# A change to a kernel

A Trainium2 kernel in raw Bass for eight cores. Each change is traced through the code before it is run; then its result is given, and at the end why.

## The inputs

From the reference program:

~~~python
D_MODEL = 1024
BATCH = 4
SEQ = 4096
DEPTH = 1
CTX_LEN = 256
GRID_W = 64
CONV_WIDTH = D_MODEL
CONV_K = 3
RET_HEADS = 8
RET_DV = D_MODEL // RET_HEADS
RET_DK = RET_DV // 2
RET_QK_WIDTH = RET_HEADS * RET_DK
RET_V_WIDTH = RET_HEADS * RET_DV
CHUNK = 128
ROPE_BASE = 10000.0
EPS = 1e-6
IN_WIDTHS = (CONV_WIDTH, CONV_WIDTH, CONV_WIDTH, CONV_WIDTH,
             RET_QK_WIDTH, RET_QK_WIDTH, RET_V_WIDTH, RET_V_WIDTH, D_MODEL, D_MODEL)
SPLIT_POINTS = tuple(int(s) for s in np.cumsum(IN_WIDTHS)[:-1])
IN_WIDTH = int(sum(IN_WIDTHS))
kernel_name = "hybrid_conv_retention_dit_block"
def setup_inputs(seed: int = 0) -> dict:
    key = jax.random.key(seed)
    ks = jax.random.split(key, 20)
    f32 = jnp.float32
    nrm = lambda k, shape, s: jax.random.normal(k, shape, f32) * s
    base_gamma = 1.0 - 2.0 ** (-5.0 - np.arange(RET_HEADS, dtype=np.float32))
    base_logit = jnp.asarray(np.log(base_gamma / (1.0 - base_gamma)), f32)
    decay_logit = base_logit[None, None, :] + nrm(ks[10], (DEPTH, 2, RET_HEADS), 0.1)
    return {
        "x": nrm(ks[0], (BATCH, SEQ, D_MODEL), 1.0),
        "c": nrm(ks[1], (BATCH, D_MODEL), 1.0),
        "ctx": nrm(ks[2], (BATCH, CTX_LEN, D_MODEL), 1.0),
        "c_ctx": nrm(ks[3], (D_MODEL,), 1.0),
        "norm_w": 1.0 + nrm(ks[4], (DEPTH, D_MODEL), 0.02),
        "ada_w": nrm(ks[5], (DEPTH, D_MODEL, 3 * D_MODEL), 0.5 * D_MODEL ** -0.5),
        "ada_b": nrm(ks[6], (DEPTH, 3 * D_MODEL), 0.02),
        "w_in": nrm(ks[7], (DEPTH, D_MODEL, IN_WIDTH), D_MODEL ** -0.5),
        "conv_w": nrm(ks[8], (DEPTH, CONV_K, CONV_WIDTH), CONV_K ** -0.5),
        "conv_b": nrm(ks[9], (DEPTH, CONV_WIDTH), 0.02),
        "decay_logit": decay_logit,
        "gn_w": 1.0 + nrm(ks[11], (DEPTH, RET_V_WIDTH), 0.02),
        "w_a": nrm(ks[12], (DEPTH, CONV_WIDTH, D_MODEL), CONV_WIDTH ** -0.5),
        "w_b": nrm(ks[13], (DEPTH, RET_V_WIDTH, D_MODEL), RET_V_WIDTH ** -0.5),
        "w_out": nrm(ks[14], (DEPTH, D_MODEL, D_MODEL), D_MODEL ** -0.5),
        "final_norm_w": 1.0 + nrm(ks[15], (D_MODEL,), 0.02),
    }
~~~

## The kernel

This version passes the check below. Parts that the changes do not touch are left out, as marked.

~~~python
import contextlib
import numpy as np
import concourse.bass as bass
import concourse.mybir as mybir
from concourse.bass_utils import run_bass_kernel_spmd
F32 = mybir.dt.float32
BF16 = mybir.dt.bfloat16
AF = mybir.ActivationFunctionType
ALU = mybir.AluOpType
D = 1024
SEQ = 4096
HALF = 2048
NCH = 16
EPS = 1e-6
H = 8
O_H, O_BG, O_CG, O_ZA, O_Q, O_K, O_V, O_ZB, O_GA, O_GB = 0, 1024, 2048, 3072, 4096, 4608, 5120, 6144, 7168, 8192
PAIR = [(16 + 2 * p, 17 + 2 * p) for p in range(8)] + [(0, 1)] + [(2 * p, 2 * p + 1) for p in range(7, -1, -1)]
CTX, OWN = 8, 9
def is_ctx(idx):
    return idx == CTX
XC_SLOT = [s % 8 for s in range(16)] + [0, 1] + [2 * (p % 2) + c for p in range(7, -1, -1) for c in range(2)]
XC_PREV = [max([t for t in range(s) if XC_SLOT[t] == XC_SLOT[s]], default=None) for s in range(34)]
XC_LANDED = [16 * XC_SLOT[:s + 1].count(XC_SLOT[s]) for s in range(34)]
ROPE_SLOT = {16 + c: c % 6 for c in range(16)}
for _i, _n in enumerate(n for p in range(7, -1, -1) for n in (2 * p + 1, 2 * p)):
    ROPE_SLOT[_n] = (16 + _i) % 6
ROPE_ORDER = [n for p in range(8) for n in PAIR[p]] + [n for i in range(OWN, OWN + 8) for n in PAIR[i]]
ROPE_PREV, ROPE_LANDED = {}, {}
for _i, _n in enumerate(ROPE_ORDER):
    _same = [m for m in ROPE_ORDER[:_i] if ROPE_SLOT[m] == ROPE_SLOT[_n]]
    ROPE_PREV[_n] = _same[-1] if _same else None
    ROPE_LANDED[_n] = 16 * (len(_same) + 1)
QROPE_LANDED = [16 * ([ROPE_SLOT[m] for m in ROPE_ORDER].count((n + 2) % 3) + n // 3 + 1) for n in range(NCH)]
# ... lines 34 to 42 stand in the diff
        tb = nb - 1
# ... lines 44 to 50 stand in the diff
    plan[4] = [("gb", 0, 2), None, ("gb", 0, 3), None, None, None]
    plan[5][0:2] = [None, None]
    early = {0: [("zb", 0, 2), ("zb", 0, 3), ("zb", 0, 4)], 1: [("zb", 0, 5), ("zb", 0, 6), None],
             2: [("zb", 0, 7), ("gb", 0, 0), None], 3: [("gb", 0, 1), None, None]}
    ring = (5, 3, 4)
    used = [0]
    def bank():
        used[0] += 1
        return ring[(used[0] - 1) % 3]
# ... lines 60 to 69 stand in the diff
            g = [x + (bank(),) if x else None for x in plan[n]]
            fill[n] = [[g[0]], [g[1]], [], [g[2], g[3]], [g[4], g[5]]] if n < NCH - 2 else [[g[0], g[1]], [g[2]], [], [g[3]], [g[4], g[5]]]
        fill[n] = [[g for g in place if g] for place in fill[n]]
    late = [x for n in range(16, 21) for x in plan[n] if x]
    late = [x + (((5, 0) if i < 8 else (3, 0, 5, 4))[i % (2 if i < 8 else 4)],) for i, x in enumerate(late)]
# ... lines 75 to 81 stand in the diff
MIX_AT = {g: i + 1 for i, g in enumerate(MIX)}
OUT_AFTER = {}
for _tb in range(4):
    _end = max(i for i, (t, _) in enumerate(MIX) if t == _tb) + 2
    OUT_AFTER[min(_end, 31)] = _tb
SEMAPHORES = (
    "consts dpn adaf0 adaf1 adaf2 adaf3 wk wq wv wzb wgb wb gate_w wo_w fnw_row gate_row out_a out_b tr0 tr1 tr2 tr3 "
    "xc0 xc1 xc2 xc3 xc4 xc5 xc6 xc7 rope0 rope1 rope2 rope3 rope4 rope5 "
    "slab0 slab1 slab2 slab3 xn0 xn1 xn2 xn3 xn4 xn5 "
    "vec_t mod_mm tok_t okey g_mm ksum_mm ck cv kvc gst k_mm v_mm kv_mm kt_mm q_mm qt_mm sc_mm ret_mm zb_mm gb_mm wb_mm "
    "hcg_mm halo_mm bgza_mm gate_mm ga_mm wa_mm out_mm "
    "tab_a cast_a sq xs aff_a ksum gtmp ck_sb cv_sb F0 v_sb stf kT_sb qdT_a Fst norm sz sig h_sb hh cv0 sza sg esq "
    "tab_d cast_d mod aff_d okey_cs okey_r xmTh gT R0 key_cs key_r R q_cs q_r Fadd PT bn bna var8 mean8 rT b1 mix_b "
    "cgh_z cgh cgh_h c1 conv t1 scR gate wo_s td res y "
    "ms rs kfo gT0 kfc stb kfb qfb Fmul rstd nmr A mix e_part e_ms e_rs"
).split()
def build_program():
    nc = bass.Bass("TRN2", target_bir_lowering=False, dynamic_dma_scratch_size=8192)
    def din(name, shape):
        return nc.dram_tensor(name, list(shape), F32, kind="ExternalInput").ap()
    x_d = din("x", (SEQ, D))
    ctx_d = din("ctx", (256, D))
    vecs_d = din("vecs", (11, D))
    ada_d = din("ada_w", (6, 128, 4096))
    wk_d = din("w_k", (128, 4096))
    wq_d = din("w_q", (128, 4096))
    wv_d = din("w_v", (128, 8192))
    wzb_d = din("w_zb", (128, 8192))
    wgb_d = din("w_gb", (128, 8192))
    wb_d = din("w_b", (128, 8192))
    wo_d = din("w_out", (2, 128, 4096))
    wA_d = din("w_conv", (4, 4, 128, 2048))
    wM_d = din("w_mix", (4, 2, 128, 2048))
    dl_d = din("dl", (1, 16))
    fnw_d = din("fnw", (1, D))
    ident_d = din("ident", (128, 128))
    dpn_d = din("dpn", (128, 512))
    pidx_d = din("pidx", (128, 22))
    rope_d = din("rope", (32, 128, 128))
    out_d = nc.dram_tensor("out", [HALF, D], F32, kind="ExternalOutput").ap()
    es = contextlib.ExitStack()
    with es:
        S = {name: es.enter_context(nc.semaphore(name)) for name in SEMAPHORES}
        PS = [es.enter_context(nc.psum_tensor(f"P{i}", [128, 512], F32)) for i in range(8)]
        def pf(i):
            return PS[i][:, :]
        def pb(i):
            return PS[i][:, :].bitcast(BF16)
        ROPE = 3584
        TMP = ROPE + 3 * 512
        QDT = TMP + 16384
        XMT = TMP + 18432
# ... lines 134 to 139 left out
        WB = WZB + 16384
        WGB = WB + 16384
        EX = WGB + 16384
        END = EX + 8192
        assert END <= 215 * 1024
        REG = []
        for nm, lo, hi in (("cm", 0, TMP), ("tm", TMP, XMT), ("xmt", XMT, VB), ("vb", VB, KT), ("kz", KT, ST), ("st", ST, WQ), ("wt", WQ, EX), ("ex", EX, END)):
            REG.append((lo, hi, es.enter_context(nc.sbuf_tensor(nm, [128, (hi - lo) // 2], BF16))))
        def at(off, shape, dt):
            esz = 2 if dt == BF16 else 4
            n = int(np.prod(shape[1:]))
            lo, hi, mem = next(r for r in REG if r[0] <= off < r[1])
            assert off % 4 == 0 and off + n * esz <= hi, (off, shape)
            ap = mem[:, (off - lo) // 2:(off - lo + n * esz) // 2]
            if dt != BF16:
                ap = ap.bitcast(dt)
            if len(shape) == 3:
                ap = ap.rearrange("p (a b) -> p a b", a=shape[1])
            elif len(shape) == 4:
                ap = ap.rearrange("p (a b c) -> p a b c", a=shape[1], b=shape[2])
            return ap
# ... lines 161 to 194 left out
        ropet = [at(ROPE + i * 512 if i < 3 else QDT + (i - 2) * 512, [128, 128], F32) for i in range(6)]
        kdeco = at(QDT, [128, 16, 8], F32)
        qdT = [at(QDT, [128, 8, 128], BF16), at(EX, [128, 8, 128], BF16)]
        MT = at(TMP, [128, 2, 4, 128], F32)
        RF = at(TMP + 4096, [128, 8, 128], F32)
        kc = at(TMP + 8192, [128, 8, 64], BF16)
        ks = at(TMP + 9216, [128, 8, 64], BF16)
        k_rb = [at(TMP + 10240 + i * 1024 if i < 2 else EX + 6144 + (i - 2) * 1024, [128, 8, 64], BF16) for i in range(4)]
        kfb = [at(TMP + 12288 + i * 2048, [128, 8, 128], BF16) for i in range(2)]
        PT = at(EX + 2048, [128, 2, 4, 128], BF16)
        q_rb = at(TMP + 10240, [128, 8, 64], BF16)
        qfb = at(TMP + 12288, [128, 8, 128], BF16)
        qf_1 = at(EX + 4096, [128, 8, 128], BF16)
        q_r1 = at(EX + 7168, [128, 8, 64], BF16)
        retn = at(TMP + 14336, [128, 1024], BF16)
        xm = [at(XMT + b * 8192, [128, 8, 512], BF16) for b in range(4)]
        vb = at(VB, [128, 16, 1024], BF16)
        kT = at(KT, [128, 16, 4, 128], BF16)
        sig = [at((EX + 4096, EX + 6144, KT, KT + 2048)[i], [128, 512], F32) for i in range(4)]
        sz = at(SZ, [128, 8, 512], F32)
        st = at(ST, [128, 16, 1024], BF16)
        mb = at(ST, [128, 4, 4096], BF16)
        wq = at(WQ, [128, 8, 512], BF16)
        wzb = at(WZB, [128, 8, 1024], BF16)
        wb = at(WB, [128, 8, 1024], BF16)
        wgb = at(WGB, [128, 8, 1024], BF16)
        wv = at(WB, [128, 8, 1024], BF16)
        wk = at(WGB, [128, 8, 512], BF16)
        xs4 = [at(WGB + 8192 + i * 2048, [128, 1024], BF16) for i in range(4)]
        xc = [at((SZ if i < 4 else WZB - 16384) + i * 4096, [128, 1024], F32) for i in range(8)]
        xso = [at(VB + i * 2048, [128, 1024], BF16) for i in range(16)]
        kfo = [at(KT + i * 1024, [128, 512], BF16) for i in range(16)]
        adaf = [at(o, [128, 4096], F32) for o in (ST, ST + 16384, WB, WZB)]
        adas = [at(KT + (i % 2) * 8192, [128, 8, 512], BF16) for i in range(4)] + [at(WB + i * 8192, [128, 8, 512], BF16) for i in range(2)]
        gT = at(ST, [128, 8, 576], BF16)
        ksum = at(ST + 9216, [128, 512], F32)
        gtmp = [at(ST + 11264 + i * 2048, [128, 512], F32) for i in range(2)]
        vtmp = [at(ST + 16384 + i * 2048, [128, 1024], BF16) for i in range(2)]
        vrow = at(WQ, [128, 1024], F32)
        dpn = at(WQ + 4096, [128, 512], F32)
        marg = at(WQ, [128, 8, 128], F32)
        diag = at(WQ + 6144, [128, 128], F32)
        dlb = at(WQ + 6656, [128, 16], F32)
        tmp16 = at(WQ + 6912, [128, 16], F32)
        bufA = at(KT, [128, 8, 2048], BF16)
        slab = [at(VB + i * 4096, [128, 8, 256], BF16) for i in range(8)]
        cgh = [at(WQ + i * 8448, [128, 2050], F32) for i in range(2)]
        h_sb = [at(WQ + 16896 + i * 2048, [128, 512], F32) for i in range(2)]
        c0 = [at(TMP + i * 4096, [128, 1024], F32) for i in range(2)]
        c1 = at(TMP + 8192, [128, 1024], F32)
        sza = [at(TMP + 12288 + i * 2048, [128, 512], F32) for i in range(2)]
        t1 = [at(WGB + i * 4096, [128, 1024], F32) for i in range(2)]
# ... lines 247 to 254 stand in the diff
        def xs(s):
            if s < 16:
                return xso[s]
            return xs4[s - 16 if s < 18 else XC_SLOT[s]]
        def xm_at(idx):
            if idx < CTX:
                return xm[(idx // 2) % 2], 256 * (idx % 2)
            if idx == CTX:
                return xm[1], 0
            a = PAIR[idx][0]
            return xm[a // 4], 128 * (a % 4)
        def lhs(idx, c, k):
            blk, lo = xm_at(idx)
            return blk[:, k, lo + c * 128:lo + (c + 1) * 128]
        def view(tb, c):
            return vb[:, 4 * tb:4 * tb + 4, :].rearrange("p n (i c t) -> p (n i) c t", i=4, c=8)[:, :, c, :]
        def heads(ap, dec):
            return ap, dec.unsqueeze(2).broadcast_to([128, 8, 64])
        KV = (5, 6)
        def tok_banks(idx):
            return (0, 1) if idx <= OWN else (0, 2)
        def pe(e):
            held = {b: () for b in range(8)}
            def mm8(b, lhs_, rhs_, wid=512):
                ins = None
                for k in range(8):
                    ins = e.matmul(pf(b)[:, 0:wid], lhsT=lhs_(k), rhs=rhs_(k), start=(k == 0), stop=(k == 7))
                return ins
            def empty(*banks):
                for b in banks:
                    for name, value in held[b]:
                        e.wait_ge(S[name], value)
            e.wait_ge(S["consts"], 64)
            for k in range(8):
                ins = e.transpose(out=pf(6)[:, k * 16:k * 16 + 11], in_=vrow[0:11, k * 128:(k + 1) * 128], identity=identf[0:11, 0:11])
            ins.then_inc(S["vec_t"], 1)
            held[6] = (("tab_d", 2),)
            for i in range(4):
                e.wait_ge(S["cast_d"], i + 1)
                e.wait_ge(S["cast_a"], i + 1)
                for c4 in range(4):
                    o = (i * 4 + c4) * 2
                    for k in range(8):
                        ins = e.matmul(pf(7)[:, o:o + 2], lhsT=adas[i][:, k, c4 * 128:(c4 + 1) * 128], rhs=scT[:, k, :], start=(k == 0), stop=(k == 7))
# ... lines 299 to 426 left out
            def query_t(n):
                empty(0)
                e.wait_ge(S["qfb"], n + 1)
                for h in range(8):
                    ins = e.transpose(out=pb(0)[:, h * 128:(h + 1) * 128], in_=(qfb if n else qf_1)[:, h, :], identity=identb)
                ins.then_inc(S["qt_mm"], 1)
                held[0] = (("qdT_a", n + 1),)
            def zb(tb, c, b):
                empty(b)
                mm8(b, lambda k: wzb[:, k, c * 128:(c + 1) * 128], lambda k: xm[tb][:, k, :]).then_inc(S["zb_mm"], 1)
                held[b] = (("sz", 8 * tb + c + 1),)
            def gb(tb, c, b):
                if tb == 0 and c == 0:
                    e.wait_ge(S["wgb"], 16)
                empty(b)
                mm8(b, lambda k: wgb[:, k, c * 128:(c + 1) * 128], lambda k: xm[tb][:, k, :]).then_inc(S["gb_mm"], 1)
                held[b] = (("sig", 8 * tb + c + 1),)
            def wb_(tb, c, b):
                if c == 0:
                    e.wait_ge(S["b1"], 8 * tb + 8)
                    if tb == 0:
                        e.wait_ge(S["wb"], 16)
                empty(b)
                mm8(b, lambda k: wb[:, k, c * 128:(c + 1) * 128], lambda k: view(tb, k)).then_inc(S["wb_mm"], 1)
                held[b] = (("mix_b", 8 * tb + c + 1),)
            def fill(groups):
                for kind, tb, c, b in groups:
                    {"zb": zb, "gb": gb, "wb": wb_}[kind](tb, c, b)
            for i in range(8):
                idx = OWN + i
                hi, lo = PAIR[idx][1], PAIR[idx][0]
                modulated(idx)
                keyval(idx, 1)
                if i:
                    kv(hi + 1)
                    key_t(hi + 1)
                if i < 7:
                    tok_t(idx + 1)
                    keyval(idx, 0)
                    kv(hi)
                    key_t(hi)
            e.wait_ge(S["wq"], 16)
            query(0)
            keyval(OWN + 7, 0)
            kv(1)
            key_t(1)
            e.wait_ge(S["wzb"], 16)
            zb(0, 0, 3)
            query_t(0)
            kv(0)
            key_t(0)
# ... lines 478 to 484 stand in the diff
                for h in range(8):
                    par, hp = h % 2, h // 2
                    b0 = 64 * par
                    ins = e.matmul(pf(sp[par])[:, hp * 128:(hp + 1) * 128], lhsT=kT[b0:b0 + 64, n, hp, :], rhs=qdT[n % 2][b0:b0 + 64, h, :],
                                   start=True, stop=True)
                ins.then_inc(S["sc_mm"], 1)
                held[sp[0]] = held[sp[1]] = (("PT", n + 1),)
            def outputs(n):
                rp = RET_PAIR[n]
                e.wait_ge(S["stb"], own(n))
                e.wait_ge(S["Fst"], n + 1)
                e.wait_ge(S["PT"], n + 1)
                for q in range(2):
                    empty(rp[q])
                    for h in range(4 * q, 4 * q + 4):
                        o = pf(rp[q])[:, (h % 4) * 128:(h % 4 + 1) * 128]
                        e.matmul(o, lhsT=PT[:, h % 2, h // 2, :], rhs=vb[:, n, h * 128:(h + 1) * 128], start=True, stop=False)
                        ins = e.matmul(o, lhsT=qdT[n % 2][:, h, :], rhs=st[:, n, h * 128:(h + 1) * 128], start=False, stop=True)
                    ins.then_inc(S["ret_mm"], 1)
                    held[rp[q]] = (("norm", 2 * n + q + 1),)
            def next_queries(n):
                if n + 1 < NCH:
                    query_t(n + 1)
                if n + 2 < NCH:
                    query(n + 2)
            for n in range(NCH):
                scores(n)
                if n:
                    next_queries(n)
                fill(FILL[n][0])
                outputs(n)
                if n == 0:
                    next_queries(n)
                fill(FILL[n][1])
                fill(FILL[n][2])
                fill(FILL[n][3])
                fill(FILL[n][4])
            def hcg(ct, tb):
                s0 = (ct // 2 % 2) * 4
                c2 = (ct % 2) * 128
                i = 4 * ct + tb + (4 * ct if ct else 0)
                pa, pc = cpair(i)
                if tb == 0 and ct % 2 == 0:
                    e.wait_ge(S[f"slab{s0 // 2}"], 32 * (ct // 4 + 1))
# ... lines 529 to 554 left out
            fill(LATE[0:6])
            hcg(0, 1)
            fill(LATE[6:8])
# ... lines 558 to 560 left out
            fill(LATE[8:])
# ... lines 562 to 575 left out
            def ga(i):
# ... lines 577 to 584 left out
                held[b] = (("sg", i + 1),)
            def wa(i):
# ... lines 587 to 591 left out
                for k in range(8):
                    if i == 0 and k in (0, 7):
                        e.wait_ge(S["A"], 13 if k == 0 else 15)
                    if tb == 2 and ct == 0 and k == 7:
                        e.wait_ge(S["A"], 16)
                    ins = e.matmul(pf(b), lhsT=slab[s0][:, k, c2:c2 + 128], rhs=bufA[:, k, tb * 512:(tb + 1) * 512], start=(k == 0), stop=(k == 7))
                ins.then_inc(S["wa_mm"], 1)
                held[b] = (("td", i + 1),)
            def out(jx):
# ... lines 601 to 604 left out
                if jx == 15:
                    for qt, b in enumerate(pp + (4, 5)):
# ... lines 607 to 632 left out
        def act(e):
# ... lines 634 to 747 left out
                    if i < 6:
                        scaled(idx + 2)
                    fstates(hi)
                    key_t(hi)
            values(0)
            fstates(1)
            key_t(1)
            def gate_z(tb, c, b):
                e.wait_ge(S["zb_mm"], 8 * tb + c + 1)
                if tb:
                    e.wait_ge(S["b1"], 8 * (tb - 1) + c + 1)
                e.activation(out=sz[:, c, :], in_=pf(b), func=AF.Silu).then_inc(S["sz"], 1)
            def gate_b(tb, c, b):
                e.wait_ge(S["gb_mm"], 8 * tb + c + 1)
                if 8 * tb + c >= 4:
                    e.wait_ge(S["mix_b"], 8 * tb + c - 3)
                e.activation(out=sig[c % 4], in_=pf(b), func=AF.Tanh, scale=0.5).then_inc(S["sig"], 1)
            def query_t(n):
                e.wait_ge(S["qt_mm"], n + 1)
                e.activation(out=qdT[n % 2], in_=pb(0).rearrange("p (a b) -> p a b", a=8), func=AF.Copy).then_inc(S["qdT_a"], 1)
            def fill(groups):
                for kind, tb, c, b in groups:
                    if kind == "zb":
                        gate_z(tb, c, b)
                    elif kind == "gb":
                        gate_b(tb, c, b)
            gate_z(0, 0, 3)
            query_t(0)
            fstates(0)
            key_t(0)
            gate_z(0, 1, 4)
            def fstate(n):
                if n:
                    e.wait_ge(S["Fadd"], n)
                else:
                    e.wait_ge(S["F0"], 1)
                e.activation(out=st[0:64, n, :], in_=RF[0:64].rearrange("p a b -> p (a b)"), func=AF.Copy).then_inc(S["Fst"], 1)
            def normed(n):
                if n:
                    e.wait_ge(S["rT"], n)
                for q in range(2):
                    e.wait_ge(S["nmr"], 2 * n + q + 1)
                    for h in range(4 * q, 4 * q + 4):
                        ins = e.activation(out=retn[:, h * 128:(h + 1) * 128], in_=pf(RET_PAIR[n][q])[:, (h % 4) * 128:(h % 4 + 1) * 128],
                                           func=AF.Identity, scale=rstd8[:, h:h + 1], bias=nmr8[:, h:h + 1])
# ... lines 793 to 802 stand in the diff
                fill(FILL[n][1])
                fill(FILL[n][2])
                fill(FILL[n][3])
                if n + 1 < NCH:
                    fstate(n + 1)
                else:
                    normed(15)
                fill(FILL[n][4])
            def hcopy(ct, tb):
                i = 4 * ct + tb
                e.wait_ge(S["hcg_mm"], i + 1)
                if i >= 2:
                    e.wait_ge(S["cgh"], i - 1)
                e.activation(out=h_sb[tb % 2], in_=pf(cpair(i + (4 * ct if ct else 0))[0]), func=AF.Copy).then_inc(S["h_sb"], 1)
            def halo(ct):
                e.wait_ge(S["halo_mm"], ct + 1)
                if ct:
                    e.wait_ge(S["cgh_h"], ct)
                e.activation(out=hh[:, 0:2], in_=pf(1)[:, 0:2], func=AF.Copy).then_inc(S["hh"], 1)
            hcopy(0, 0)
            fill(LATE[0:6])
            hcopy(0, 1)
            fill(LATE[6:8])
            hcopy(0, 2)
            hcopy(0, 3)
            halo(0)
            fill(LATE[8:])
            for ct in range(8):
                if ct:
                    for tb in range(4):
                        hcopy(ct, tb)
                    halo(ct)
                for hf in range(2):
                    e.wait_ge(S["cgh_h"], ct + 1)
                    if ct:
                        e.wait_ge(S["A"], 2 * ct - 1 + hf)
                    e.activation(out=c0[hf], in_=cgh[ct % 2][:, hf * 1024 + 1:hf * 1024 + 1025], func=AF.Identity,
                                 scale=vT[:, ct, 4:5], bias=vT[:, ct, 6:7]).then_inc(S["cv0"], 1)
                for tb in range(4):
                    i = 4 * ct + tb
                    e.wait_ge(S["bgza_mm"], i + 1)
                    if i >= 2:
                        e.wait_ge(S["t1"], i - 1)
# ... lines 846 to 853 stand in the diff
            def squares_out(jx):
                r, q = jx % 6, jx % 4
                if jx == 15:
                    e.wait_ge(S["esq"], 15)
                    for qt in range(4):
                        o = qt * 256
                        e.wait_ge(S["res"], 31 + qt)
                        e.activation(out=sqd[:, o:o + 256], in_=xn[r][:, o:o + 256], func=AF.Square, accum_out=ssq[:, qt:qt + 1]).then_inc(S["esq"], 1)
                    return
                e.wait_ge(S["res"], 2 * jx + 2)
                if jx:
                    e.wait_ge(S["esq"], jx)
                if jx >= 4:
                    e.wait_ge(S["e_ms"], jx - 3)
                e.activation(out=sqd, in_=xn[r], func=AF.Square, accum_out=ssb[q]).then_inc(S["esq"], 1)
            ga(0)
            ga(1)
            for i in range(32):
                if i + 2 < 32:
                    ga(i + 2)
                if i in OUT_AFTER:
                    for j in range(4):
                        squares_out(4 * OUT_AFTER[i] + j)
        def dve(e):
            e.wait_ge(S["consts"], 64)
            e.tensor_copy(out=identb, in_=identf).then_inc(S["tab_d"], 1)
            e.wait_ge(S["vec_t"], 1)
            e.tensor_copy(out=vT[:, :, 0:11], in_=pf(6)[:, 0:128].rearrange("p (a b) -> p a b", a=8)[:, :, 0:11]).then_inc(S["tab_d"], 1)
            e.memset(neghalf, -0.5)
            e.memset(onesb, 1.0).then_inc(S["tab_d"], 1)
            e.wait_ge(S["tab_a"], 2)
            f, b = nlg[:, 0:8], nlg[:, 8:16]
            for dst, src, col in ((kdec[:, 0:8], f, 1), (kdec[:, 8:16], b, 0), (qdec[:, 0:8], f, 2), (qdec[:, 8:16], b, 3),
                                  (kdecc[0][:, 0:8], f, 4), (kdecc[0][:, 8:16], b, 0), (kdecc[1][:, 0:8], f, 1), (kdecc[1][:, 8:16], b, 5)):
                e.tensor_scalar(out=dst, in0=src, scalar1=pidx[:, col:col + 1], scalar2=None, op0=ALU.mult)
            for c in range(16):
                e.tensor_scalar(out=kdeco[:, c, :], in0=b, scalar1=pidx[:, 6 + c:7 + c], scalar2=None, op0=ALU.mult)
            e.tensor_scalar(out=d2048, in0=b, scalar1=2048.0, scalar2=None, op0=ALU.mult)
            e.tensor_scalar(out=dch, in0=nlg, scalar1=128.0, scalar2=None, op0=ALU.mult).then_inc(S["tab_d"], 1)
            e.wait_ge(S["tab_a"], 3)
            e.tensor_scalar(out=qdec, in0=qdec, scalar1=0.125, scalar2=None, op0=ALU.mult).then_inc(S["tab_d"], 1)
            def cast(i):
                e.wait_ge(S[f"adaf{i}"], 16)
                if i >= 2:
# ... lines 898 to 902 left out
            for h in range(8):
                ins = e.tensor_scalar(out=marg[:, h, :], in0=dpn[:, 0:128], scalar1=nlg[:, h:h + 1], scalar2=None, op0=ALU.mult)
            ins.then_inc(S["tab_d"], 1)
            e.wait_ge(S["tab_d"], 6)
            for h in range(8):
                ins = e.scalar_tensor_tensor(out=marg[:, h, :], in0=dpn[:, 128:256], scalar=nlg[:, 8 + h:9 + h], in1=marg[:, h, :], op0=ALU.mult, op1=ALU.add)
            ins.then_inc(S["tab_d"], 1)
            e.wait_ge(S["tab_d"], 7)
            for h in range(8):
                iv, col = (dpn[:, 256:384], nlg[:, h:h + 1]) if h % 2 == 0 else (dpn[:, 384:512], nlg[:, 8 + h:9 + h])
                ins = e.scalar_tensor_tensor(out=marg[:, h, :], in0=iv, scalar=col, in1=marg[:, h, :], op0=ALU.mult, op1=ALU.subtract)
# ... lines 914 to 917 left out
            for h in range(8):
                ins = e.tensor_tensor(out=MT[:, h % 2, h // 2, :], in0=marg[:, h, :], in1=diag, op=ALU.mult)
# ... lines 920 to 930 left out
            e.tensor_tensor(out=Amod, in0=Amod, in1=vT[:, :, 2:3].broadcast_to([128, 8, 2]), op=ALU.mult).then_inc(S["mod"], 1)
            def affine(idx):
# ... lines 933 to 938 left out
                for k in range(4):
                    ins = e.tensor_scalar(out=blk[:, k, lo:lo + 256], in0=src[:, k * 256:(k + 1) * 256], scalar1=Amod[:, k, r:r + 1],
                                          scalar2=modT[:, k, r:r + 1], op0=ALU.mult, op1=ALU.add)
                ins.then_inc(S["aff_d"], 1)
            def rotate(b, slot):
                src = pf(b).rearrange("p (h t f) -> p h t f", h=8, t=2)
                tab = ropet[slot]
                e.tensor_tensor(out=kc, in0=pf(b).rearrange("p (h f) -> p h f", h=8), in1=tab[:, 0:64].unsqueeze(1).broadcast_to([128, 8, 64]), op=ALU.mult)
                e.tensor_tensor(out=ks[:, :, 0:32], in0=src[:, :, 1, :], in1=tab[:, 64:96].unsqueeze(1).broadcast_to([128, 8, 32]), op=ALU.mult)
                return e.tensor_tensor(out=ks[:, :, 32:64], in0=src[:, :, 0, :], in1=tab[:, 96:128].unsqueeze(1).broadcast_to([128, 8, 32]), op=ALU.mult)
# ... lines 949 to 967 left out
            def gsum(k, b):
# ... lines 969 to 972 left out
                e.scalar_tensor_tensor(out=gT[:, k, 64:576], in0=pf(b), scalar=Amod[:, k, 0:1], in1=gtmp[k % 2], op0=ALU.mult, op1=ALU.add).then_inc(S["gT"], 1)
# ... lines 974 to 984 left out
            for q in range(2):
                ins = e.tensor_tensor(out=RF[64:128, q * 4:(q + 1) * 4, :], in0=pf(6 + q)[64:128, :].rearrange("p (a b) -> p a b", a=4),
                                      in1=d2048[64:128, q * 4:(q + 1) * 4].unsqueeze(2).broadcast_to([64, 4, 128]), op=ALU.mult)
# ... lines 988 to 1009 left out
            def rstates(n):
# ... lines 1011 to 1016 left out
                for q in range(2):
                    if q and n < 15:
                        e.wait_ge(S["stf"], 2 * (14 - n) + 1)
                    for h in range(4 * q, 4 * q + 4):
                        ins = e.scalar_tensor_tensor(out=RF[64:128, h, :], in0=RF[64:128, h, :], scalar=dch[64:128, 8 + h:9 + h],
                                                     in1=pf(KV[q])[64:128, (h % 4) * 128:(h % 4 + 1) * 128], op0=ALU.mult, op1=ALU.add)
# ... lines 1023 to 1046 left out
                key(hi)
                if i:
                    rstates(hi + 1)
                if i < 7:
                    affine(idx + 1)
                    key(lo)
                    rstates(hi)
            query(0)
            key(0)
            rstates(1)
            query(1)
            def branch(tb, c, b):
                e.wait_ge(S["wb_mm"], 8 * tb + c + 1)
                e.scalar_tensor_tensor(out=mb[:, tb, c * 512:(c + 1) * 512], in0=sig[c % 4], scalar=1.0, in1=pf(b), op0=ALU.add, op1=ALU.mult).then_inc(S["mix_b"], 1)
            def fill(groups):
                for kind, tb, c, b in groups:
                    if kind == "wb":
                        branch(tb, c, b)
            def gated(tb):
                for m in range(4):
                    e.wait_ge(S[f"tr{m}"], 256 * (tb + 1))
                e.wait_ge(S["sz"], 8 * tb + 8)
                for c in range(8):
                    e.scalar_tensor_tensor(out=view(tb, c), in0=view(tb, c), scalar=vT[:, c, 7:8], in1=sz[:, c, :].rearrange("p (a b) -> p a b", a=16),
                                           op0=ALU.mult, op1=ALU.mult).then_inc(S["b1"], 1)
            def factors(n):
                for q in range(2):
                    hs = slice(4 * q, 4 * q + 4)
                    e.wait_ge(S["ret_mm"], 2 * n + q + 1)
                    for h in range(4 * q, 4 * q + 4):
                        ins = e.bn_stats(out=bst[:, h, :], in_=pf(RET_PAIR[n][q])[:, (h % 4) * 128:(h % 4 + 1) * 128])
                    ins.then_inc(S["bn"], 1)
                    e.wait_ge(S["bn"], 2 * n + q + 1)
                    for h in range(4 * q, 4 * q + 4):
                        ins = e.bn_aggr(out=bmv[:, h, :], in_=bst[:, h, :])
                    ins.then_inc(S["bna"], 1)
                    e.wait_ge(S["bna"], 2 * n + q + 1)
                    if n:
                        e.wait_ge(S["norm"], 2 * n - 1 + q)
                    e.tensor_scalar(out=rstd8[:, hs], in0=bmv[:, hs, 1], scalar1=EPS, scalar2=None, op0=ALU.add).then_inc(S["var8"], 1)
                    e.tensor_scalar(out=nmr8[:, hs], in0=bmv[:, hs, 0], scalar1=-1.0, scalar2=None, op0=ALU.mult).then_inc(S["mean8"], 1)
            def blocks_t(n):
                e.wait_ge(S["norm"], 2 * n + 2)
                e.transpose(out=st[:, n, :], in_=retn.rearrange("p (c j f) -> p j c f", c=8, j=4)).then_inc(S["rT"], 1)
# ... lines 1091 to 1104 stand in the diff
                fill(FILL[n][2])
                if n + 1 < NCH:
                    e.wait_ge(S["Fmul"], n + 1)
                    e.wait_ge(S["stf"], 2 * (14 - n) + 2)
                    e.tensor_tensor(out=RF[0:64].rearrange("p a b -> p (a b)"), in0=RF[0:64].rearrange("p a b -> p (a b)"), in1=st[0:64, n + 1, :],
                                    op=ALU.add).then_inc(S["Fadd"], 1)
                if n > 4 and n % 4 == 1:
                    gated(n // 4 - 1)
                fill(FILL[n][3])
                fill(FILL[n][4])
            for i in range(2):
                ins = e.memset(cgh[i][:, 0:1], 0.0)
            ins.then_inc(S["cgh_z"], 1)
            def hmul(ct, tb):
                i = 4 * ct + tb
                e.wait_ge(S["h_sb"], i + 1)
                e.tensor_tensor(out=cgh[ct % 2][:, 1 + tb * 512:1 + (tb + 1) * 512], in0=pf(cpair(i + (4 * ct if ct else 0))[1]), in1=h_sb[tb % 2],
                                op=ALU.mult).then_inc(S["cgh"], 1)
            def halo(ct):
                e.wait_ge(S["hh"], ct + 1)
                e.tensor_tensor(out=cgh[ct % 2][:, 2049:2050], in0=pf(1)[:, 2:3], in1=hh[:, 0:1], op=ALU.mult).then_inc(S["cgh_h"], 1)
            hmul(0, 0)
            blocks_t(15)
            fill(LATE[0:6])
            hmul(0, 1)
            fill(LATE[6:8])
            gated(3)
            hmul(0, 2)
            hmul(0, 3)
            halo(0)
            fill(LATE[8:])
            e.tensor_copy(out=scR, in_=scT[:, :, 0:1].broadcast_to([128, 8, 128])).then_inc(S["scR"], 1)
            for ct in range(8):
                if ct:
                    for tb in range(4):
                        hmul(ct, tb)
                    halo(ct)
                for hf in range(2):
                    T0 = hf * 1024
                    e.wait_ge(S["cv0"], 2 * ct + hf + 1)
                    if hf == 0:
                        e.wait_ge(S["cgh_h"], ct + 1)
                    if ct or hf:
                        e.wait_ge(S["conv"], 2 * ct + hf)
                    e.scalar_tensor_tensor(out=c1, in0=cgh[ct % 2][:, T0:T0 + 1024], scalar=vT[:, ct, 3:4], in1=c0[hf], op0=ALU.mult, op1=ALU.add).then_inc(S["c1"], 1)
                    e.wait_ge(S["c1"], 2 * ct + hf + 1)
                    e.scalar_tensor_tensor(out=c0[hf], in0=cgh[ct % 2][:, T0 + 2:T0 + 1026], scalar=vT[:, ct, 5:6], in1=c1, op0=ALU.mult, op1=ALU.add).then_inc(S["conv"], 1)
                for tb in range(4):
                    hf = tb // 2
                    e.wait_ge(S["sza"], 4 * ct + tb + 1)
                    if ct and tb % 2 == 0:
                        e.wait_ge(S["A"], 2 * ct - 1 + hf)
                    e.tensor_tensor(out=t1[hf][:, (tb % 2) * 512:(tb % 2 + 1) * 512], in0=pf(cpair(8 * ct + 4 + tb)[0]), in1=sza[tb % 2], op=ALU.mult).then_inc(S["t1"], 1)
# ... lines 1158 to 1162 left out
                if ct in (5, 6):
# ... lines 1164 to 1166 left out
                    e.scalar_tensor_tensor(out=wo[hv], in0=wo[hv], scalar=0.5, in1=gxb[:, hv * 512:(hv + 1) * 512].unsqueeze(1).broadcast_to([128, 8, 512]),
                                           op0=ALU.mult, op1=ALU.mult).then_inc(S["wo_s"], 1)
            def mixed(i):
                e.wait_ge(S["sg"], i + 1)
# ... lines 1171 to 1173 left out
                e.scalar_tensor_tensor(out=td[i % 2], in0=sg[i % 3], scalar=1.0, in1=pf(2 + i % 2), op0=ALU.add, op1=ALU.mult).then_inc(S["td"], 1)
            def residual(jx):
                r = jx % 6
                e.wait_ge(S[f"xn{r}"], 16 * (2 * (jx // 6) + 1))
                if jx == 15:
                    for qt, b in enumerate((6, 7, 4, 5)):
# ... lines 1180 to 1187 left out
            def final(jx):
                r, q = jx % 6, jx % 4
                e.wait_ge(S["e_rs"], jx + 1)
                for lo, hi in ((0, 512), (512, 1024)) if jx == 15 else ((0, 1024),):
                    e.scalar_tensor_tensor(out=xn[r][:, lo:hi], in0=xn[r][:, lo:hi], scalar=rsb[q], in1=fnwb[:, lo:hi], op0=ALU.mult, op1=ALU.mult).then_inc(S["y"], 1)
# ... lines 1193 to 1203 left out
        def pool(e):
# ... lines 1205 to 1208 left out
            def rms(idx):
                for s in (2 * idx, 2 * idx + 1):
                    i = XC_SLOT[s]
                    e.wait_ge(S["sq"], s + 1)
                    e.tensor_scalar(out=msb[i], in0=ssb[i], scalar1=1.0 / D, scalar2=EPS, op0=ALU.mult, op1=ALU.add).then_inc(S["ms"], 1)
# ... lines 1214 to 1217 left out
            def okey(c):
                e.wait_ge(S["okey_r"], c + 1)
                e.tensor_tensor(out=kfo[c].rearrange("p (h f) -> p h f", h=8), in0=k_rb[c % 2], in1=heads(None, kdeco[:, c, :])[1], op=ALU.mult).then_inc(S["kfo"], 1)
# ... lines 1221 to 1233 left out
            def decayed(dst, src, dec):
                e.tensor_tensor(out=dst[:, :, 0:64], in0=src, in1=heads(None, dec[:, 0:8])[1], op=ALU.mult)
                return e.tensor_tensor(out=dst[:, :, 64:128], in0=src, in1=heads(None, dec[:, 8:16])[1], op=ALU.mult)
# ... lines 1237 to 1282 left out
            weights("wb", wb, wb_d)
# ... lines 1284 to 1287 left out
            for n in range(NCH):
                if n + 1 < NCH:
# ... lines 1290 to 1294 left out
                    e.tensor_tensor(out=RF[0:64], in0=RF[0:64], in1=dch[0:64, 0:8].unsqueeze(2).broadcast_to([64, 8, 128]), op=ALU.mult).then_inc(S["Fmul"], 1)
                    e.wait_ge(S["Fmul"], n + 1)
                if 0 < n < NCH - 2:
                    query(n + 2)
                for q in range(2):
# ... lines 1300 to 1304 left out
                    e.tensor_tensor(out=nmr8[:, hs], in0=nmr8[:, hs], in1=rstd8[:, hs], op=ALU.mult).then_inc(S["nmr"], 1)
# ... lines 1306 to 1315 left out
            for ct in range(8):
                for hf in range(2):
                    e.wait_ge(S["conv"], 2 * ct + hf + 1)
                    e.wait_ge(S["t1"], 4 * ct + 2 * hf + 2)
                    e.tensor_tensor(out=bufA[:, ct, hf * 1024:(hf + 1) * 1024], in0=c0[hf], in1=t1[hf], op=ALU.mult).then_inc(S["A"], 1)
# ... lines 1321 to 1329 left out
            def mixed(i):
                tb, ct = MIX[i]
                m = mb[:, tb, ct * 512:(ct + 1) * 512]
                e.wait_ge(S["td"], i + 1)
                e.tensor_tensor(out=m, in0=m, in1=td[i % 2], op=ALU.add).then_inc(S["mix"], 1)
            def factor(jx):
                q = jx % 4
                if jx == 15:
# ... lines 1338 to 1344 left out
                    e.tensor_scalar(out=t, in0=t, scalar1=1.0 / D, scalar2=EPS, op0=ALU.mult, op1=ALU.add).then_inc(S["e_part"], 1)
                    e.wait_ge(S["esq"], 19)
                    e.wait_ge(S["e_part"], 3)
                    e.tensor_scalar(out=msb[q], in0=ssq[:, 3:4], scalar1=1.0 / D, scalar2=t, op0=ALU.mult, op1=ALU.add).then_inc(S["e_ms"], 1)
                else:
                    e.wait_ge(S["esq"], jx + 1)
                    e.tensor_scalar(out=msb[q], in0=ssb[q], scalar1=1.0 / D, scalar2=EPS, op0=ALU.mult, op1=ALU.add).then_inc(S["e_ms"], 1)
# ... lines 1352 to 1360 left out
        def sp(e):
# ... lines 1362 to 1368 left out
            def rows(idx):
                for c, n in enumerate(PAIR[idx]):
# ... lines 1371 to 1425 left out
            for n in range(NCH):
                if n + 2 < NCH:
# ... lines 1428 to 1455 left out
            for half, name in enumerate(("out_a", "out_b")):
# ... lines 1457 to 1465 left out
        def _(e):
            sp(e)
# ... lines 1468 to 1521 left out
    for core in range(8):
# ... lines 1523 to 1536 left out
    for core in range(8):
# ... lines 1538 to 1550 left out
~~~

## The check

Each version is built for the chip and then run in the instruction-level simulator with its race detector on. The run must end, and the outputs must be finite and agree with the reference within bounds. A version can fail by a data race, a semaphore race, a deadlock, NaN or inf, wrong values, a read of memory that it has not written, or a refusal by the build. The simulator fills memory that was never written with NaN and refuses most reads of bytes that still belong to an earlier tile.

## Change 1, to the kernel above

~~~diff
--- before.py
+++ after.py
@@ -34,9 +34,8 @@
 def own(n):
     return NCH - n
 G_ORDER = [0, 1, 2, 4, 3, 5, 6, 7]
-PAIRS = [(1, 2), (3, 4), (6, 7)]
-SC_PAIR = [PAIRS[2 * n % 3] if n < 4 else PAIRS[0] for n in range(NCH)]
-RET_PAIR = [PAIRS[(2 * n + 1) % 3] if n < 4 else PAIRS[2] for n in range(NCH)]
+SC_PAIR = (1, 2)
+RET_PAIR = [(3, 4) if n in (0, 2) else (6, 7) for n in range(NCH)]
 def fillers():
     plan = {}
     for nb in range(1, 5):
@@ -44,7 +43,7 @@
         z = nb if nb < 4 else None
         order = [("gb", tb, 2), ("gb", tb, 3), ("zb", z, 0), ("zb", z, 1), ("zb", z, 2), ("zb", z, 3),
                  ("zb", z, 4), ("zb", z, 5), ("wb", tb, 0), ("gb", tb, 4), ("wb", tb, 1), ("gb", tb, 5),
-                 ("wb", tb, 2), ("gb", tb, 6), ("wb", tb, 3), ("gb", tb, 7), ("zb", z, 7), ("zb", z, 6),
+                 ("wb", tb, 2), ("gb", tb, 6), ("wb", tb, 3), ("gb", tb, 7), ("zb", z, 6), ("zb", z, 7),
                  ("wb", tb, 4), ("wb", tb, 5), ("wb", tb, 6), ("wb", tb, 7), ("gb", z, 0), ("gb", z, 1)]
         for i in range(4):
             plan[4 * nb + i + 1] = [g if g[1] is not None else None for g in order[6 * i:6 * i + 6]]
@@ -60,10 +59,10 @@
     fill, qbank = {}, {0: 2, 1: 7}
     for n in range(NCH):
         if n < 4:
-            qbank[n + 2] = 5
-            b = PAIRS[(2 * n + 2) % 3]
-            e = [g + ((b[0], 5 if n else b[1], b[0])[i],) if g else None for i, g in enumerate(early[n])]
-            fill[n] = [[e[0]], [], [e[1]], [], []] if n else [[e[0], e[1]], [], [], [], [e[2]]]
+            qbank[n + 2] = 5 if n else 7
+            banks = (5, RET_PAIR[n - 1][0]) if n else (6, 5, 6)
+            e = [g + (banks[i],) for i, g in enumerate(early[n]) if g]
+            fill[n] = [[], e[0:1], e[1:], [], []] if n else [e[0:2], [], [], [], e[2:]]
         else:
             if n < NCH - 2:
                 qbank[n + 2] = bank()
@@ -75,7 +74,7 @@
     return fill, qbank, late
 FILL, QBANK, LATE = fillers()
 def cpair(i):
-    p = (3, 1)[i] if i < 2 else 2 + 2 * (i % 3)
+    p = (1, 3)[i] if i < 2 else 2 + 2 * (i % 3)
     return p, p + 1
 MIX = [(tb, ct) for tb in (0, 1) for ct in range(4)] + [(0, ct) for ct in range(4, 8)]
 MIX += [(1, ct) for ct in range(4, 8)] + [(tb, ct) for tb in (2, 3) for ct in range(8)]
@@ -247,8 +246,8 @@
         gxb = at(WGB + 8192, [128, 1024], F32)
         fnwb = at(WGB + 12288, [128, 1024], F32)
         scR = at(WQ + 20992, [128, 8, 128], BF16)
-        sg = [at(TMP + i * 2048, [128, 512], F32) for i in range(3)]
-        td = [at(TMP + 6144 + i * 2048, [128, 512], F32) for i in range(2)]
+        sg = [at(EX + i * 2048, [128, 512], F32) for i in range(3)]
+        td = [at((EX + 6144, QDT)[i], [128, 512], F32) for i in range(2)]
         wo = [at(WB + i * 8192, [128, 8, 512], BF16) for i in range(2)]
         xn = [at(WQ + i * 4096, [128, 1024], F32) for i in range(6)]
         sqd = at(TMP + 12288, [128, 1024], F32)
@@ -478,7 +477,7 @@
             query(1)
             zb(0, 1, 4)
             def scores(n):
-                sp = SC_PAIR[n]
+                sp = SC_PAIR
                 e.wait_ge(S["qdT_a"], n + 1)
                 e.wait_ge(S["kT_sb"], own(n))
                 empty(*sp)
@@ -793,10 +792,12 @@
                     ins.then_inc(S["norm"], 1)
             fstate(0)
             for n in range(NCH):
+                if 0 < n < 4:
+                    query_t(n + 1)
                 if n:
                     normed(n - 1)
-                    if n + 1 < NCH:
-                        query_t(n + 1)
+                if 4 <= n < NCH - 1:
+                    query_t(n + 1)
                 fill(FILL[n][0])
                 if n == 0:
                     query_t(1)
@@ -846,8 +847,6 @@
                     e.activation(out=sza[tb % 2], in_=pf(cpair(8 * ct + 4 + tb)[1]), func=AF.Silu).then_inc(S["sza"], 1)
             def ga(i):
                 e.wait_ge(S["ga_mm"], i + 1)
-                if i == 0:
-                    e.wait_ge(S["A"], 16)
                 if i >= 3:
                     e.wait_ge(S["td"], i - 2)
                 e.activation(out=sg[i % 3], in_=pf(4 + i % 2), func=AF.Tanh, scale=0.5).then_inc(S["sg"], 1)
@@ -1091,14 +1090,14 @@
             for n in range(NCH):
                 e.wait_ge(S["sc_mm"], n + 1)
                 for par in range(2):
-                    ins = e.tensor_tensor(out=PT[:, par], in0=pf(SC_PAIR[n][par]).rearrange("p (a b) -> p a b", a=4), in1=MT[:, par], op=ALU.mult)
+                    ins = e.tensor_tensor(out=PT[:, par], in0=pf(SC_PAIR[par]).rearrange("p (a b) -> p a b", a=4), in1=MT[:, par], op=ALU.mult)
                 ins.then_inc(S["PT"], 1)
                 if 0 < n < NCH - 2:
                     query(n + 2)
                 fill(FILL[n][0])
+                factors(n)
                 if n:
                     blocks_t(n - 1)
-                factors(n)
                 if n == 0:
                     query(2)
                 fill(FILL[n][1])
~~~

### Trace

1. Hunks in order.
 - `SC_PAIR` becomes (1,2) throughout. `RET_PAIR` becomes (3,4) for n = 0 and 2, else (6,7).
 - `fillers` order: zb 6 now precedes zb 7.
 - `fillers` early part: `qbank[2]` goes 5→7, and the early banks and places change.
 - `cpair`: i = 0 gives (1,2), i = 1 gives (3,4).
 - `sg` moves to EX, EX+2048, EX+4096; `td` moves to EX+6144 and QDT.
 - PE `scores` and the DVE PT multiply index the new `SC_PAIR`.
 - ACT: for n = 1..3 `query_t(n+1)` comes before `normed(n-1)`.
 - ACT `ga(0)` loses `S["A"] >= 16`.
 - DVE: `factors(n)` comes before `blocks_t(n-1)`.

2. Early plan by hand.
 - n=0: banks (6,5,6), so zb2→6 and zb3→5 in place 0, zb4→6 in place 4.
 - n=1: zb5→5 in place 1, zb6→`RET_PAIR[0][0]`=3 in place 2.
 - n=2: zb7→5 in place 1, gb0→`RET_PAIR[1][0]`=6 in place 2.
 - n=3: gb1→5 in place 1.
 - Queries: 0→2, 1→7, 2→7, 3, 4 and 5→5.
 `e` holds one to three items and never runs past `banks`. From n=4 the ring starts with `used` = 0, so the banks it gives by position are unchanged.

3. PE at n=0. `scores(0)` empties 1 and 2. zb2 and zb3 empty 6 and 5, last used by kv(0). kv's `held` is left out; ACT runs `fstates(0)` before `gate_z(0, 1, 4)`, ahead of everything it does for zb2. `outputs(0)` empties 3 and 4, held on sz 1 and sz 2. Query 2 empties 7, held by query 1, which DVE consumes before its loop. zb4 empties 6 on sz 3, raised in ACT's `FILL[0][0]`. No wait points at later work.

4. PE at n=1. Banks 1 and 2 are held on PT 1. Query 3 on 5 needs sz 4. `outputs(1)` needs sz 5 on bank 6 and query 2 consumed on bank 7; DVE does `query(2)` at n=0 after `factors(0)`. zb5 on 5 needs query 3 consumed; DVE does that right after PT 2, before its fills. zb6 on 3 needs ("norm", 1), from ACT `normed(0)` in the same iteration, before ACT's place 2. That norm follows `bn_stats` of the bank through bn, bna, var8 and nmr, so the DVE read of bank 3 is over as well.

5. PE at n=2 and n=3. `outputs(2)` on (3,4): sz 7 and norm 2. zb7 on 5: query 4 consumed. gb0 on 6: norm 3, from ACT `normed(1)` at n=2. `outputs(3)` on (6,7): sig 1 and norm 4. Query 5 on 5: sz 8. gb1 on 5: query 5 consumed. At n=4 query 6 on 5 waits sig 2, gb(0,2) on 3 waits norm 5, gb(0,3) on 4 waits norm 6. The sz, sig and norm counts are all raised by ACT before or beside those trips.

6. Can ACT's earlier `query_t(n+1)` close a cycle? At n=1 it waits qt_mm 3, so PE needs `scores(1)` and qfb 3. Bank 0 is freed by qdT_a 2, raised in ACT's n=0. Pool's query 2 follows DVE's `query(2)`, behind `factors(0)`, which needs only `outputs(0)`. The Pool lines placing it are left out; none of the printed inputs needs norm 1. At n=2 qfb 4 comes from Pool's `query(3)`, printed before its nmr work of n=1. At n=3 qfb 5 comes from `query(4)` in Pool's n=2, whose predecessor nmr(1) needs norm 2 at most, given by ACT at n=1. Meanwhile `outputs(n)` need not wait on the normed call that was moved back: (6,7) and (3,4) alternate. No cycle.

7. Is qdT overwritten early by that move? ACT `query_t(2)` writes `qdT[0]`, read by `scores(0)` and `outputs(0)`. Its qt_mm 3 comes from a PE transpose behind those matmuls, and the Trainium skill's TensorE page says matmuls complete in program order. The read is over.

8. DVE swap. `factors(n)` overwrites rstd8 and nmr8 under `S["norm"] >= 2n-1+q`, so each half waits for its own normed half. `blocks_t(n-1)` then waits norm 2n. For 0 < n < 15 `normed(n)` waits rT n, raised in DVE's iteration n, and runs in ACT's n+1. Could `factors(n)` now block `blocks_t(n-1)` for ever? `outputs(n)` for n≥4 waits norm 2n on (6,7); `normed(n-1)` needs rT n-1, from DVE's previous iteration. At n=15 the same holds with rT 14. `gated(0)` at n=5 needs rT 4, given in that iteration before it.

9. The zb 6/7 swap. zb_mm counts in issue order and `gate_z` waits 8·tb+c+1. With 6 then 7 the counts 7 and 8 now belong to their own group, and `held` sz 7 and 8 match ACT's order.

10. `branch` reads sig without a sig wait; it is enough that PE has seen it before the matmul whose wb_mm `branch` awaits. For wb(0,0) in plan[6], sig 1 was awaited by `outputs(3)` on bank 6 and sig 2 by query 6 on bank 5 at n=4. Both precede. Late banks are unchanged: wb(3,4) at i=16 follows i=13 on bank 0, which awaited sig 29; wb(3,5) follows i=15 on bank 4, sig 30.

11. `cpair`. hcg(0,0) takes (1,2), held on PT 16, instead of (3,4). hcg(0,1) takes (3,4), last ring holders. hcg(0,2) is (6,7), hcg(0,3) is (2,3). Halo uses bank 1, now last used as the h bank of tb 0. hcg's hold lines are left out; ACT `hcopy` and DVE `hmul` both index `cpair`, so the readers follow.

12. `sg` and `td` bytes. QDT = TMP+16384 and the region ends at TMP+18432, so `td[1]` fits its 2048 bytes exactly. EX is 8192 bytes: three sg plus `td[0]` fill it exactly.
 Old contents:
 - EX..2048 is `qdT[1]`, read by PE `outputs(15)`.
 - EX+2048..4096 is PT, read by PE.
 - EX+4096 is `sig[0]` and EX+6144 is `sig[1]`, read by DVE.
 - QDT is `qdT[0]`, read by PE.
 ACT's sg writes follow ga_mm, behind PE's matmuls. For `sg[2]`, the last `sig[0]` read is mix_b 29. ACT waits cgh_h 2 and later, raised by DVE after `LATE[8:]`; VectorE is strict FIFO and a held bank 3 is emptied on mix_b 29 before PE reuses it. For `td[0]` over `sig[1]`, the same cgh_h waits cover DVE's last `sig[1]` read, and DVE's sg wait in `mixed` brings that back before it writes `td[0]`.

13. What did `S["A"] >= 16` protect? Old sg occupied TMP..6144, over c0 and c1, read by Pool for A. The new bytes touch neither. `sqd` at TMP+12288 overlaps only `sza`, whose DVE reads precede the res that `squares_out` awaits. PSUM for ga is ordered by ga_mm. DVE's lines in `mixed` are partly left out; its td no longer overlaps c0 or c1.

14. Weighing. No printed line yields a race, a cycle or a stale operand. The riskiest new access is ACT writing sg in EX with the A wait gone; `e.wait_ge(S["ga_mm"], i + 1)` together with the earlier cgh_h waits closes it. The remaining risk lies in hidden Pool order and hcg holds. The version should pass.

Verdict before the run: it passes the check (chance of passing: 86 in 100).

### Result

The version passed the check. It also gave the right result on a Trainium2 chip.

## Why change 1 passed

A near version failed with a data race:

~~~text
PsumBankConflict: PSUM bank conflict (core 0): PE WRITE(P5) and the earlier Activation READ(P5) both use PSUM bank 5, partitions 0-31, and nothing orders them: the earlier instruction is Activation instruction #462 and engine PE is only synchronized with Activation instructions through #461.
Prior Instruction I-7027 : ACT Activation out=[dt.float32@kz_set+7168:[[8192, 128], [1, 512]]] in=[dt.float32@P5_set:[[512, 128], [1, 512]], 0, 1, 0] func=ActivationFunctionType.Silu  update:S[sz]++1
[cut]
~~~

From that version to this one:

~~~diff
--- before.py
+++ after.py
@@ -44,5 +44,5 @@
         order = [("gb", tb, 2), ("gb", tb, 3), ("zb", z, 0), ("zb", z, 1), ("zb", z, 2), ("zb", z, 3),
                  ("zb", z, 4), ("zb", z, 5), ("wb", tb, 0), ("gb", tb, 4), ("wb", tb, 1), ("gb", tb, 5),
-                 ("wb", tb, 2), ("gb", tb, 6), ("wb", tb, 3), ("gb", tb, 7), ("zb", z, 7), ("zb", z, 6),
+                 ("wb", tb, 2), ("gb", tb, 6), ("wb", tb, 3), ("gb", tb, 7), ("zb", z, 6), ("zb", z, 7),
                  ("wb", tb, 4), ("wb", tb, 5), ("wb", tb, 6), ("wb", tb, 7), ("gb", z, 0), ("gb", z, 1)]
         for i in range(4):
~~~

The weak spot is the end of the n = 15 trip. `held[b] = (("sz", 8 * tb + c + 1),)` names a count by channel, while ACT raises `sz` in issue order, so the two agree only if 6 is issued before 7. That rule comes from the code.

In the near version `("zb", z, 7), ("zb", z, 6)` puts zb(3,7) on bank 4 and zb(3,6) on bank 5. ACT's read for channel 7 raises `sz` to 31, the count held on bank 5, while its read of bank 5 comes next and raises 32. `LATE[0]`, wb(2,4) on bank 5, can then write under that read. The message fits: a Silu into `sz`, offset 7168 (channel 6, taking `SZ` 16384 bytes into its region), with PE synchronized one ACT instruction short. It does not name the matmul, so wb(2,4) is likely. After n = 7 and 11 PE rewrites channel 7's bank before channel 6's, and that earlier write waits for the full 16 or 24.

The kernel before the change had 7 before 6 as well. There `p = (3, 1)[i]` likely made hcg(0,0) empty bank 4, held on 32, first (hold line left out). `(1, 3)[i]` removes that. In the passing version zb(3,7) is on bank 5, held on 32.

The trace in hindsight. The forecast was right. Step 9 decided it: counts 7 and 8 "now belong to their own group". It did not follow the old order to bank 5 and `LATE[0]`, nor see in step 11 that moving hcg(0,0) drops the bank 4 wait.

Step 8 is false on "rT 4, given in that iteration before it": `blocks_t(3)` runs in iteration 4, and iteration 5 gives rT 5. Step 13 is false on "Old sg occupied TMP..6144, over c0 and c1": `c1` starts at TMP+8192, so old `sg` overlapped `c0` only; old `td` reached `c1`. Its "overlaps only `sza`" is too narrow as well: `sqd` also lies over `qfb` and `retn`, whose last reads come earlier.

Steps 3, 6, 11 and 13 rest partly on left-out lines. The pass settles those doubts for the simulator, and the chip run gave the right result.

To carry over. When a change reorders groups or moves banks, check that each count a bank holds is the one its own reader raises in issue order, and list the bank waits that a moved user no longer makes.
